# A change to a kernel

A Trainium2 kernel in raw Bass. Each change is traced through the code before it is run; then its result is given, and at the end why.

## The inputs

From the reference program:

~~~python
D_MODEL = 1024
BATCH = 1
SEQ = 512
DEPTH = 2
DEC_BATCH = 1
DEC_SEQ = 32
PAST_LEN = 256
CHUNK = 64
Q_BLOCK = 128
HEAD_DIM = 64
ROPE_THETA = 10000.0
NORM_EPS = 1e-6
NEG_INF = -1e30
POOL_WINDOWS = (2, 4, 8, 16)
POOL_GROUPS = len(POOL_WINDOWS)
POOL_DIM = D_MODEL // 2
POOL_GROUP_DIM = POOL_DIM // POOL_GROUPS
POOL_HIST = max(POOL_WINDOWS) - 1
DSA_HEADS = (D_MODEL // 2) // HEAD_DIM
DSA_KV_HEADS = 2
DSA_TOPK = 256
IDX_HEADS = 4
IDX_DIM = 64
SB_HEADS = (D_MODEL // 2) // HEAD_DIM
DIFF_HEADS = (D_MODEL // 2) // (2 * HEAD_DIM)
MOE_GROUPS = 4
MOE_EXPERTS_PER_GROUP = 4
MOE_EXPERTS = MOE_GROUPS * MOE_EXPERTS_PER_GROUP
MOE_TOPK_INNER = 2
MOE_HIDDEN = D_MODEL // 2
N_EVEN = (DEPTH + 1) // 2
N_ODD = DEPTH // 2
EVEN_WIDTHS = (POOL_DIM, DSA_HEADS * HEAD_DIM, DSA_KV_HEADS * HEAD_DIM, DSA_KV_HEADS * HEAD_DIM,
               IDX_HEADS * IDX_DIM, IDX_DIM, IDX_HEADS)
EVEN_IN = sum(EVEN_WIDTHS)
EVEN_MIX = POOL_DIM + DSA_HEADS * HEAD_DIM
~~~

The reference program's inputs, by name, type and shape:

~~~text
x_prompt: float32 [1, 512, 1024]
x_sample: float32 [1, 32, 1024]
cache_pool: float32 [1, 1, 15, 512]
cache_dsa_k: float32 [1, 1, 256, 2, 64]
cache_dsa_v: float32 [1, 1, 256, 2, 64]
cache_idx_k: float32 [1, 1, 256, 64]
cache_sb_k: float32 [1, 1, 256, 8, 64]
cache_sb_v: float32 [1, 1, 256, 8, 64]
cache_diff_k: float32 [1, 1, 256, 4, 2, 64]
cache_diff_v: float32 [1, 1, 256, 4, 128]
norm_mix: float32 [2, 1024]
norm_ffn: float32 [2, 1024]
norm_final: float32 [1024]
w_in_even: float32 [1, 1024, 1604]
w_pool: float32 [1, 4, 128, 128]
pool_scale: float32 [1, 512]
w_out_even: float32 [1, 1024, 1024]
w_in_odd: float32 [1, 1024, 3072]
diff_lambda: float32 [1, 4, 64]
diff_subln: float32 [1, 128]
w_out_odd: float32 [1, 1024, 1024]
moe_w_group: float32 [2, 1024, 4]
moe_b_group: float32 [2, 4]
moe_w_expert: float32 [2, 4, 1024, 4]
moe_b_expert: float32 [2, 4, 4]
moe_w1: float32 [2, 16, 1024, 512]
moe_w3: float32 [2, 16, 1024, 512]
moe_w2: float32 [2, 16, 512, 1024]
~~~

## The kernel

This version passes the check below. Parts that the changes do not touch are left out, as marked.

~~~python
import concourse.bass as bass
from concourse import mybir
from contextlib import ExitStack
F32 = mybir.dt.float32
U32 = mybir.dt.uint32
I32 = mybir.dt.int32
ALU = mybir.AluOpType
ACT = mybir.ActivationFunctionType
AX_X = mybir.AxisListType.X
P = 128
DM = 1024
KC = DM // P
SEQ, DEC, PAST = 512, 32, 256
NT = 5
ROWS = [P] * 4 + [DEC]
NTOK = SEQ + DEC
NKEY = SEQ + PAST + DEC
HD = 64
CHUNK = 64
HIST = 15
WINDOWS = (2, 4, 8, 16)
UEXT = HIST + SEQ + HIST + DEC
USAM = HIST + SEQ + HIST
PROMPT_SEL, SAMPLE_SEL = 128, 72
KIW = 68
NE = 16
FH = 512
CAP = 96
EPS = 1e-6
NEG = -1e30
TAKEN = -3e38
LAM_INIT = 0.8 - 0.6 * 0.7408182206817179
C_COS, C_SIN, C_ID, C_CHUNK, C_CAUSAL, C_RCNT, C_IOTA, C_TOKEN = 0, 160, 320, 448, 960, 1472, 1536, 1632
C_N = 1637
S_U, S_Q, S_KV = 0, 1, 2
SB_K, SB_V, SB_Q = 0, 1, 2
DF_K, DF_V, DF_Q = 4, 0, 1
OUT_EVEN, OUT_ODD = (0, 4), (2, 4)
W1, W3, W2 = (1, 3), (2, 5), (0, 4)
def tok(t):
    return slice(P * t, P * t + ROWS[t])
def keys_at(t):
    return (0, P * (t + 1), P * t) if t < 4 else (SEQ, PAST + DEC, SEQ + PAST)
def key_blocks(t):
    return [(b, P) for b in range(t + 1)] if t < 4 else [(4, P), (5, P), (6, DEC)]
def own_block(t):
    return t if t < 4 else 6
HEADS = {"dsa": 8, "sb": 8, "diff": 4}
LAG = {"dsa": 1, "sb": 2, "diff": 2}
TURN = {"dsa": "act", "sb": "dve", "diff": "act"}
def schedule(mech):
    steps = [("P", 0)]
    for t in range(NT):
        if t + 1 < NT:
            steps.append(("P", t + 1))
        if t > 0:
            steps.append(("O", t - 1))
        steps.append(("A", t))
        if mech == "dsa" and t < 4:
            steps.append(("U", t))
    return steps + [("O", NT - 1)]
def bank_plan():
    plan = []
    def norm(n):
        for t in range(NT):
            for j in range(2):
                plan.append((("xT", n, t, j), "dve"))
# ... lines 68 to 101 left out
    def project_out(layer):
        for t in range(NT):
            for j in range(2):
                plan.append((("y", layer, t, j), "dve"))
# ... lines 106 to 125 left out
def stream_kernel(nc, x_prompt, x_sample, cache_pool, cache_dsa_k, cache_dsa_v, cache_idx_k, cache_sb_k,
# ... lines 127 to 132 left out
    NB = 6
# ... lines 134 to 140 left out
    with ctx:
        def sb(name, shape, dt=F32):
            return ctx.enter_context(nc.sbuf_tensor(name, shape, dt))
        def sem(name):
            return ctx.enter_context(nc.semaphore(name))
        h = sb("h", [P, NT, DM])
        normed = sb("normed", [P, NT * DM])
        xT = sb("xT", [P, KC, NTOK])
        slot = sb("slot", [P, 6, 4096])
        const = sb("const", [P, C_N])
# ... lines 151 to 153 left out
        xn = normed[:, :].rearrange("p (t d) -> p t d", t=NT)
        mixT = normed[:, 0:8 * NTOK].rearrange("p (f n) -> p f n", f=8)
        spare = normed[:, 8 * NTOK:NT * DM]
        cos = const[:, C_COS:C_COS + 160].rearrange("p (t e) -> p t e", t=NT)
        sin = const[:, C_SIN:C_SIN + 160].rearrange("p (t e) -> p t e", t=NT)
# ... lines 159 to 188 left out
        def area(n):
            nonlocal at
            at += n
            return arena[:, at - n:at]
# ... lines 193 to 220 left out
        vodd = values.rearrange("p (b n) -> p b n", b=7)
        hid = arena[:, 0:4 * NTOK].rearrange("p (m n) -> p m n", m=4)
        silu = arena[:, 4 * NTOK:6 * NTOK].rearrange("p (r s n) -> p r s n", r=2, s=2)
        xg = arena[:, 0:3072].rearrange("p (r d) -> p r d", r=3)
        xgT = arena[:, 3072:4608].rearrange("p (r k n) -> p r k n", r=2, k=KC)
# ... lines 226 to 243 left out
        y_rows = arena[:, 9976:9986].bitcast(U32).rearrange("p (c t) -> p c t", c=2)
        most_int = arena[:, 9988:9989].bitcast(I32)
        junk = xT[:, 0:2, :].rearrange("p k n -> p (k n)")[:, 0:DM]
        fin = normed[:, :].rearrange("p (t d) -> p t d", t=NT)
# ... lines 248 to 251 left out
        bank = ctx.enter_context(nc.psum_tensor("bank", [P, 8, 512], F32))
        x_dram = [nc.dram_tensor(f"normed_rows{l}", [NTOK, DM], F32, kind="Internal").ap() for l in range(2)]
        y_dram = [nc.dram_tensor(f"expert_rows{l}", [NE * CAP, DM], F32, kind="Internal").ap()
# ... lines 255 to 273 left out
        std_ready = sem("std_ready")
        xn_ready = sem("xn_ready")
        zeros_set = sem("zeros_set")
        rope_out = sem("rope_out")
        index_ready = sem("index_ready")
        soft_ready = sem("soft_ready")
        tail_ready = sem("tail_ready")
        expo_in = sem("expo_in")
        exp_done = sem("exp_done")
        prob_ready = sem("prob_ready")
        osq_ready = sem("osq_ready")
        ors_ready = sem("ors_ready")
        sums_ready = sem("sums_ready")
        pooled_ready = sem("pooled_ready")
        lam_dots = sem("lam_dots")
        lam_exps = sem("lam_exps")
        out_rows = sem("out_rows")
        out_vals = sem("out_vals")
        out_pool = sem("out_pool")
        out_y = sem("out_y")
        route_in = sem("route_in")
        route_exp = sem("route_exp")
        moe_g = [sem(f"moe_g{l}") for l in range(2)]
        moe_u = [sem(f"moe_u{l}") for l in range(2)]
        moe_y = [sem(f"moe_y{l}") for l in range(2)]
        silu_done = [sem(f"silu_done{l}") for l in range(2)]
        hid_done = [sem(f"hid_done{l}") for l in range(2)]
        y_added = [sem(f"y_added{l}") for l in range(2)]
        x_stored = [sem(f"x_stored{l}") for l in range(2)]
        xg_in = [[sem(f"xg_in{l}{r}") for r in range(3)] for l in range(2)]
        xg_turned = [sem(f"xg_turned{l}") for l in range(2)]
        xgT_ready = [sem(f"xgT_ready{l}") for l in range(2)]
        up_done = [sem(f"up_done{l}") for l in range(2)]
        gsilu_done = [sem(f"gsilu_done{l}") for l in range(2)]
        ghid_done = [sem(f"ghid_done{l}") for l in range(2)]
        down_done = [sem(f"down_done{l}") for l in range(2)]
        yrow_ready = [sem(f"yrow_ready{l}") for l in range(2)]
        y_stored = [[sem(f"y_stored{l}{r}") for r in range(2)] for l in range(2)]
        picked_in = [[sem(f"picked_in{l}{t}") for t in range(NT)] for l in range(2)]
        lists_in = sem("lists_in")
        mask_ready = sem("mask_ready")
        experts_done = sem("experts_done")
        fin_ready = sem("fin_ready")
        act_step = sem("act_step")
        dve_step = sem("dve_step")
        pool_step = sem("pool_step")
        block = ctx.enter_context(nc.Block())
        def crowded(eng, l):
            taken(eng, ("list", l))
            return eng.value_load(most_int[0:1, 0:1], min_val=0, max_val=NTOK) > CAP
        def filled(eng, key):
            eng.wait_ge(bank_filled, number[key] + 1)
            return bank[:, number[key] % NB, :]
        def taken(eng, key):
            eng.wait_ge(bank_read[reader[key]], rank[key])
        MECHS = ("dsa", "sb", "diff")
        tiles_before = {m: NT * i for i, m in enumerate(MECHS)}
        heads_before = {"dsa": 0, "sb": 8 * NT, "diff": 16 * NT}
        maps_before = {"dsa": 0, "sb": 8 * NT, "diff": 16 * NT}
        scores_before = maps_before
        def head_no(mech, t, hd):
            return heads_before[mech] + t * HEADS[mech] + hd
        def map_no(mech, t, hd, c):
            n = 2 if mech == "diff" else 1
            return maps_before[mech] + (t * HEADS[mech] + hd) * n + c
        def rope_no(mech, t, part):
            return (0 if mech == "dsa" else 2 * NT) + 2 * t + part
        def rows2d(ap):
            return ap.rearrange("a b s g d -> (a b s) (g d)")
        @block.sync
        def _(sp):
            sp.dma_start(h[:, 0:4, :], x_prompt[0].rearrange("(t p) d -> p t d", p=P)).then_inc(x_in, 16)
            sp.dma_start(h[0:DEC, 4, :], x_sample[0]).then_inc(x_in, 16)
            sp.dma_start(const[:, :], constants).then_inc(const_in, 16)
            for n, g in enumerate((norm_mix[0], norm_ffn[0], norm_mix[1], norm_ffn[1])):
                sp.dma_start(g_norm[:, n, :], g.rearrange("(p k) -> p k", k=KC)).then_inc(small_in, 16)
            for f in range(1):
                sp.dma_start(slot[:, S_U, :].rearrange("p (k n) -> p k n", k=KC),
                             w_in_even[0].rearrange("(p k) n -> p k n", k=KC)[:, :, 0:512])\
                  .then_inc(slot_in[S_U], 16)
            sp.dma_start(histrow[0:HIST, :], cache_pool[0, 0]).then_inc(hist_in, 16)
            sp.dma_start(slot[:, S_KV, :].rearrange("p (k n) -> p k n", k=KC),
                         w_in_even[0].rearrange("(p k) n -> p k n", k=KC)[:, :, 1024:1536])\
              .then_inc(slot_in[S_KV], 16)
            sp.dma_start(kiw, w_in_even[0].rearrange("(p k) n -> p k n", k=KC)[:, :, 1536:1536 + KIW])\
              .then_inc(kiw_in, 16)
            sp.dma_start(slot[:, S_Q, :].rearrange("p (k n) -> p k n", k=KC),
                         w_in_even[0].rearrange("(p k) n -> p k n", k=KC)[:, :, 512:1024])\
              .then_inc(slot_in[S_Q], 16)
# ... lines 363 to 387 left out
            def w_out_load(w, slots, waits):
                for j in range(2):
                    waits[j]()
                    sp.dma_start(slot[:, slots[j], :].rearrange("p (k n) -> p k n", k=4),
                                 w[0].rearrange("(k p) n -> p k n", p=P)[:, 4 * j:4 * j + 4, :])\
                      .then_inc(slot_in[slots[j]], 16)
            w_out_load(w_out_even, OUT_EVEN, (lambda: sp.wait_ge(bank_filled, number[("us",)] + 1),
                                              lambda: None))
            def w13_load(l, e, par, first=None):
                for w, s in ((moe_w1, W1), (moe_w3, W3)):
                    if first:
                        first(s[par])
                    sp.dma_start(slot[:, s[par], :].rearrange("p (k n) -> p k n", k=KC),
                                 w[l, e].rearrange("(p k) n -> p k n", k=KC)).then_inc(w13_in[l][par], 16)
            def w2_load(l, e, par, first=None):
                if first:
                    first(W2[par])
                sp.dma_start(slot[:, W2[par], :].rearrange("p (k n) -> p k n", k=4),
                             moe_w2[l, e].rearrange("(k p) n -> p k n", p=P)).then_inc(w2_in[l][par], 16)
            def experts(l, first):
                for par in range(2):
                    w13_load(l, par, par, first)
                    w2_load(l, par, par, first)
                full = crowded(sp, l)
                with sp.If(full):
                    with sp.Fori(0, NE // 2 - 1) as i:
                        for par in range(2):
                            sp.wait_ge(moe_y[l], (2 * i + par + 1) * NT)
                            w13_load(l, 2 * i + 2 + par, par)
                            w2_load(l, 2 * i + 2 + par, par)
                    sp.wait_ge(moe_y[l], NE * NT)
                with sp.Else():
                    with sp.Fori(0, NE // 2 - 1) as i:
                        for par in range(2):
                            sp.wait_ge(up_done[l], 2 * i + par + 1)
                            w13_load(l, 2 * i + 2 + par, par)
                            sp.wait_ge(down_done[l], 2 * i + par + 1)
                            w2_load(l, 2 * i + 2 + par, par)
                    sp.wait_ge(down_done[l], NE)
            def mixer_left(layer, mech, freed):
                def wait(s):
                    key = freed.get(s)
                    sp.wait_ge(bank_filled, number[key] + 1)
                    if s in (3, 5):
                        sp.wait_ge(out_read, tiles_before[mech] + NT)
                        taken(sp, (mech, "oT", NT - 1))
                return wait
# ... lines 435 to 437 left out
            def odd_load(s, c, then):
                if then:
                    sp.wait_ge(bank_filled, number[then] + 1)
                sp.dma_start(slot[:, s, :].rearrange("p (k n) -> p k n", k=KC),
                             w_in_odd[0].rearrange("(p k) n -> p k n", k=KC)[:, :, 512 * c:512 * c + 512])\
                  .then_inc(slot_in[s], 16)
# ... lines 444 to 447 left out
            def cache_load(k, v, mech):
                for b in range(2):
                    src_k, src_v = k[0, 0, P * b:P * b + P], v[0, 0, P * b:P * b + P]
                    src_k = src_k.rearrange("p g d -> p (g d)") if mech == "sb" else \
                        src_k.rearrange("p g c d -> p (g c d)")
                    sp.dma_start(crow[:, b, :], src_k).then_inc(krow_in, 16)
                    sp.dma_start(vodd[:, 4 + b, :], src_v.rearrange("p g d -> p (g d)")).then_inc(vrow_in, 16)
# ... lines 455 to 458 left out
            def after_sb():
                sp.wait_ge(bank_filled, number[("sb", "q", 4)] + 1)
            def after_diff_k():
                sp.wait_ge(out_filled, head_no("sb", 4, 7) + 1)
                cache_load(cache_diff_k, cache_diff_v, "diff")
                sp.wait_ge(bank_filled, number[("diff", "k", 4)] + 1)
# ... lines 465 to 478 left out
        def _(pe):
            turn = [0]
            def fill(key):
                i = number[key]
                assert turn[0] == i, (key, plan[turn[0]])
                turn[0] += 1
                if i >= NB:
                    taken(pe, plan[i - NB][0])
                return bank[:, i % NB, :]
            def weights(s, n=KC):
                return slot[:, s, :].rearrange("p (k n) -> p k n", k=n)
            def turn_norm(n):
                for t in range(NT):
                    pe.wait_ge(xn_ready, NT * n + t + 1)
                    r = ROWS[t]
                    src = xn[0:r, t, :].rearrange("r (p k) -> r k p", k=KC)
                    for j in range(2):
                        b = fill(("xT", n, t, j))
                        for k in range(4):
                            last = nc.tensor.transpose(b[:, P * k:P * k + r], src[:, 4 * j + k, :],
                                                       ident[0:r, 0:r])
                        last.then_inc(bank_filled, 1)
            def xT_ready(n, t):
                taken(pe, ("xT", n, t, 1))
            def project(key, t, w, n):
                b = fill(key)
                for k in range(KC):
                    last = nc.tensor.matmul(b[0:ROWS[t], 0:n], xT[:, k, tok(t)], w[:, k, 0:n],
                                            start=(k == 0), stop=(k == KC - 1))
                last.then_inc(bank_filled, 1)
            def transposes(key, srcs, r):
                b = fill(key)
                for i, s in enumerate(srcs):
                    last = nc.tensor.transpose(b[0:s.shape[1], P * i:P * i + r], s, ident[0:r, 0:r])
                last.then_inc(bank_filled, 1)
# ... lines 514 to 526 left out
            for f in range(4):
                for k in range(KC):
                    last = nc.tensor.matmul(b[:, DEC * f:DEC * f + DEC], weights(S_U)[:, k, P * f:P * f + P],
                                            xT[:, k, SEQ:NTOK], start=(k == 0), stop=(k == KC - 1))
            last.then_inc(bank_filled, 1)
            b = fill(("hist",))
# ... lines 533 to 647 left out
            def step_O(mech, t):
                tile = tiles_before[mech] + t
                pe.wait_ge(out_read, tile + 1)
                r = ROWS[t]
                transposes((mech, "oT", t), [orow[0:r, tile % 2, P * i:P * i + P] for i in range(4)], r)
            def step_U(g):
                if g == 0:
                    pe.wait_ge(wpool_in, 16)
                pe.wait_ge(pooled_ready, g + 1)
                for key, rhs, n in ((("dsa", "a", g), pooled, SEQ), (("dsa", "as", g), pooled_s, DEC)):
                    b = fill(key)
                    nc.tensor.matmul(b[:, 0:n], wpool[:, g, :], rhs,
                                     start=True, stop=True).then_inc(bank_filled, 1)
            def attention(mech):
                for kind, t in schedule(mech):
                    if kind == "P":
                        step_P(mech, t)
                    elif kind == "A":
                        step_A(mech, t)
                    elif kind == "O":
                        step_O(mech, t)
                    else:
                        step_U(t)
            def slot_count(s, mech):
                loads = {"dsa": (0, 1, 2), "out0": (0, 4), "sb": (0, 1, 2), "diff": (4, 0, 1), "out1": (2, 4)}
                n = 0
                for name, slots in loads.items():
                    n += slots.count(s)
                    if name == mech:
                        return 16 * n
# ... lines 678 to 693 left out
            def router(l):
                b = fill(("router", l))
                for t in range(NT):
                    xT_ready(2 * l + 1, t)
                    for k in range(KC):
                        last = nc.tensor.matmul(b[0:ROWS[t], 20 * t:20 * t + 20], xT[:, k, tok(t)],
                                                w_router[:, l, k, :], start=(k == 0), stop=(k == KC - 1))
                last.then_inc(bank_filled, 1)
# ... lines 702 to 724 left out
            def experts(l):
                for who in ("act", "dve"):
                    pe.wait_ge(bank_read[who], max(rank[k] for k, v in plan[0:number[("list", l)] + 1]
                                                   if v == who))
                pe.wait_ge(out_read, NT if l == 0 else 3 * NT)
                full = crowded(pe, l)
                with pe.If(full):
                    all_tokens(l)
                with pe.Else():
                    own_tokens(l)
            def turn_rows(l, e, r3, par):
                pe.wait_ge(xg_in[l][r3], 16 * (e // 3) + 16)
                if e > 0:
                    pe.wait_ge(xgT_ready[l], e)
                for k in range(KC):
                    last = nc.tensor.transpose(bank[:, k // 4, CAP * (k % 4):CAP * (k % 4) + CAP],
                                               xg[0:CAP, r3, :].rearrange("r (p k) -> r k p", k=KC)[:, k, :],
                                               ident[0:CAP, 0:CAP])
                last.then_inc(xg_turned[l], 1)
            def up(l, e, par):
                pe.wait_ge(w13_in[l][par], 32 * (e // 2) + 32)
                pe.wait_ge(xgT_ready[l], e + 1)
                if e >= 2:
                    pe.wait_ge(ghid_done[l], e - 1)
                for w, b in ((W1, 2 + 2 * par), (W3, 3 + 2 * par)):
                    for m in range(4):
                        for k in range(KC):
                            last = nc.tensor.matmul(bank[:, b, CAP * m:CAP * m + CAP],
                                                    weights(w[par])[:, k, P * m:P * m + P],
                                                    xgT[:, par, k, :], start=(k == 0), stop=(k == KC - 1))
                last.then_inc(up_done[l], 1)
            def down(l, e, par):
                pe.wait_ge(w2_in[l][par], 16 * (e // 2) + 16)
                pe.wait_ge(ghid_done[l], e + 1)
                if e >= 1:
                    pe.wait_ge(yrow_ready[l], e)
                for j in range(2):
                    for m in range(4):
                        last = nc.tensor.matmul(bank[0:CAP, 6 + j, :], ghid[:, par, m, :],
                                                weights(W2[par], 4)[:, m, 512 * j:512 * j + 512],
                                                start=(m == 0), stop=(m == 3))
                last.then_inc(down_done[l], 1)
            def own_tokens(l):
                turn_rows(l, 0, 0, 0)
                for e in range(NE):
                    if e + 1 < NE:
                        turn_rows(l, e + 1, (e + 1) % 3, (e + 1) % 2)
                    up(l, e, e % 2)
                    if e > 0:
                        down(l, e - 1, (e - 1) % 2)
                down(l, NE - 1, (NE - 1) % 2)
            def all_tokens(l):
                with pe.Fori(0, NE // 2) as i:
                    for par in range(2):
                        expert_body(l, 2 * i + par, i, par)
            def expert_body(l, n, pairs, par):
                pe.wait_ge(w13_in[l][par], 32 * pairs + 32)
                pe.wait_ge(y_added[l], NT * n + 1)
                for m in range(4):
# ... lines 784 to 786 left out
                    for w, first, done in ((W1, 4 * (m % 2), moe_g[l]), (W3, 4 * (m % 2) + 2, moe_u[l])):
                        for k in range(KC):
                            for s in range(2):
                                last = nc.tensor.matmul(bank[:, first + s, 0:NTOK // 2],
                                                        weights(w[par])[:, k, P * m:P * m + P],
                                                        xT[:, k, NTOK // 2 * s:NTOK // 2 * (s + 1)],
                                                        start=(k == 0), stop=(k == KC - 1))
                        last.then_inc(done, 1)
# ... lines 795 to 820 left out
        def _(act):
            chain = [0]
            def link(ins):
                chain[0] += 1
                ins.then_inc(act_step, 1)
                act.wait_ge(act_step, chain[0])
            def copy_out(key, dst, src):
                return nc.scalar.copy(dst, src)
            def read(ins):
                ins.then_inc(bank_read["act"], 1)
            def norm(n):
                if n == 0:
                    act.wait_ge(zeros_set, 1)
                    act.wait_ge(x_in, 32)
                for t in range(NT):
                    if n in (1, 3):
                        taken(act, ("y", n // 2, t, 1))
                    if n in (2, 4) and t == 0:
                        act.wait_ge(experts_done, n // 2)
                    if n in (1, 3) and t == 0:
                        pass
                    r = ROWS[t]
                    nc.scalar.activation(junk[0:r, :], h[0:r, t, :], ACT.Square,
                                         accum_out=ssq[0:r, n, t:t + 1]).then_inc(squared, 1)
                    act.wait_ge(squared, NT * n + t + 1)
                act.wait_ge(mean_ready, n + 1)
                nc.scalar.activation(std[:, n, :], mean[:, n, :], ACT.Sqrt).then_inc(std_ready, 1)
# ... lines 848 to 944 left out
            def head_key(n):
                m, t, hd = heads[n]
                return (m, "pT", t, hd)
            def step_O(mech, t):
                r = ROWS[t]
                src = filled(act, (mech, "oT", t))[:, :].rearrange("p (f n) -> p f n", f=4)[:, :, 0:r]
                f = 0 if mech == "sb" else 4
                if mech == "diff":
                    if t == 0:
                        act.wait_ge(lam_exps, 2)
                    read(nc.scalar.activation(mixT[:, f:f + 4, tok(t)], src, ACT.Copy, scale=gain_out))
                else:
                    read(nc.scalar.copy(mixT[:, f:f + 4, tok(t)], src))
            def step_U(g):
                for key, lo_, hi_ in ((("dsa", "a", g), 0, SEQ), (("dsa", "as", g), SEQ, NTOK)):
                    b = filled(act, key)
                    read(nc.scalar.activation(mixT[:, g, lo_:hi_], b[:, 0:hi_ - lo_], ACT.Copy,
                                              scale=scale_pool[:, g:g + 1]))
            def attention(mech):
                for kind, t in schedule(mech):
                    if kind == "P":
                        step_P(mech, t)
                    elif kind == "A":
                        step_A(mech, t)
                    elif kind == "O":
                        step_O(mech, t)
                    else:
                        step_U(t)
            def router(l):
                act.wait_ge(route_in, l + 1)
                nc.scalar.activation(r_exp, r_arg, ACT.Exp).then_inc(route_exp, 1)
            def all_tokens(l):
                with act.Fori(0, NE // 2) as i:
                    for par in range(2):
                        n = 2 * i + par
                        for m in range(4):
                            act.wait_ge(moe_g[l], 4 * n + (m + 1))
                            if m >= 2:
                                act.wait_ge(hid_done[l], 4 * n + (m - 1))
                            nc.scalar.activation(silu[:, m % 2, :, :],
                                                 bank[:, 4 * (m % 2):4 * (m % 2) + 2, 0:NTOK // 2],
                                                 ACT.Silu).then_inc(silu_done[l], 1)
            def own_silu(l, e):
                act.wait_ge(up_done[l], e + 1)
                if e > 0:
                    act.wait_ge(ghid_done[l], e)
                nc.scalar.activation(gsilu, bank[:, 2 + 2 * (e % 2), 0:4 * CAP], ACT.Silu)\
                  .then_inc(gsilu_done[l], 1)
            def own_rows(l, e):
                act.wait_ge(down_done[l], e + 1)
                if e >= 2:
                    act.wait_ge(y_stored[l][e % 2], 16 * (e // 2))
                nc.scalar.copy(yrow[0:CAP, e % 2, :].rearrange("p (j n) -> p j n", j=2), bank[0:CAP, 6:8, :])\
                  .then_inc(yrow_ready[l], 1)
                act.wait_ge(yrow_ready[l], e + 1)
                act.dma_start(y_dram[l][CAP * e:CAP * e + CAP, :], yrow[0:CAP, e % 2, :])\
                   .then_inc(y_stored[l][e % 2], 16)
            def experts(l):
                for t in range(NT):
                    act.wait_ge(xn_ready, NT * (2 * l + 1) + t + 1)
                    act.dma_start(x_dram[l][P * t:P * t + ROWS[t], :], xn[0:ROWS[t], t, :])\
                       .then_inc(x_stored[l], 16)
                router(l)
                full = crowded(act, l)
                with act.If(full):
                    all_tokens(l)
                with act.Else():
                    for e in range(NE):
                        own_silu(l, e)
                        if e > 0:
                            own_rows(l, e - 1)
                    own_rows(l, NE - 1)
# ... lines 1017 to 1020 left out
            b = filled(act, ("us",))
            read(nc.scalar.copy(uT[:, :, USAM:UEXT], b[:, 0:4 * DEC].rearrange("p (f n) -> p f n", f=4)))
            b = filled(act, ("hist",))
            read(nc.scalar.copy(uT[:, :, HIST + SEQ:USAM],
                                b[:, 0:64].rearrange("p (f n) -> p f n", f=4)[:, :, 0:HIST]))
            for i, (key, dst) in enumerate(((("pool_p",), pool_p), (("pool_s",), pool_s))):
                b = filled(act, key)
                link_dst = (poolout, histrow)[i][0:HIST, :]
                chain[0] += 1
                read(nc.scalar.copy(link_dst, b[0:HIST, :]))
                act.wait_ge(bank_read["act"], rank[key])
                act.dma_start(dst[0, 0], link_dst).then_inc(out_pool, 16)
                chain[0] -= 1
            attention("dsa")
            norm(1)
            experts(0)
            act.wait_ge(lam_dots, 1)
            nc.scalar.activation(lam_exp, lam_dot, ACT.Exp).then_inc(lam_exps, 1)
            norm(2)
            attention("sb")
            attention("diff")
            norm(3)
            experts(1)
            norm(4)
        @block.vector
        def _(dve):
            chain = [0]
            tt = nc.vector.tensor_tensor
            def link(ins):
                chain[0] += 1
                ins.then_inc(dve_step, 1)
                dve.wait_ge(dve_step, chain[0])
            def read(ins, key):
                ins.then_inc(bank_read["dve"], 1)
                dve.wait_ge(bank_read["dve"], rank[key])
            link(nc.vector.memset(stats[:, :], 1.0))
            link(nc.vector.memset(logits, 0.0))
            nc.vector.memset(uT[:, :, 0:HIST], 0.0).then_inc(zeros_set, 1)
            def norm(n):
                dve.wait_ge(squared, NT * (n + 1))
                nc.vector.tensor_scalar(mean[:, n, :], ssq[:, n, :], 1.0 / DM, EPS, ALU.mult, ALU.add)\
                  .then_inc(mean_ready, 1)
                dve.wait_ge(std_ready, n + 1)
                link(nc.vector.reciprocal(rstd[:, n, :], std[:, n, :]))
                for t in range(NT):
                    r = ROWS[t]
                    if n < 4:
                        nc.vector.tensor_scalar(xn[0:r, t, :], h[0:r, t, :], rstd[0:r, n, t:t + 1], None,
                                                ALU.mult).then_inc(xn_ready, 1)
                    else:
                        if t == 0:
                            dve.wait_ge(gfin_in, 16)
                        nc.vector.scalar_tensor_tensor(out=fin[0:r, t, :], in0=h[0:r, t, :],
                                                       scalar=rstd[0:r, n, t:t + 1], in1=gfin[0:r, :],
                                                       op0=ALU.mult, op1=ALU.mult).then_inc(fin_ready, 1)
                if n == 4:
                    return
                for t in range(NT):
                    r = ROWS[t]
                    for j in range(2):
                        key = ("xT", n, t, j)
                        b = filled(dve, key)[:, :].rearrange("p (k n) -> p k n", k=4)[:, :, 0:r]
                        g = g_norm[:, n, 4 * j:4 * j + 4].unsqueeze(2).broadcast_to([P, 4, r])
                        read(tt(xT[:, 4 * j:4 * j + 4, tok(t)], b, g, ALU.mult), key)
            def rope_products(bank_ap, t, c, n, at_):
                r = ROWS[t]
                hd = n // HD
                x4 = bank_ap[0:r, c:c + n].rearrange("p (h s e) -> p h s e", s=2, e=32)
                for table, dst in ((cos, ropeA), (sin, ropeB)):
                    tab = table[0:r, t, :].unsqueeze(1).unsqueeze(1).broadcast_to([r, hd, 2, 32])
                    last = tt(dst[0:r, at_:at_ + n].rearrange("p (h s e) -> p h s e", s=2, e=32), x4, tab,
                              ALU.mult)
                return last
            def rope_free(mech, t, part):
                n = rope_no(mech, t, part)
                if n > 0:
                    dve.wait_ge(rope_out, n)
            def step_P(mech, t):
                r = ROWS[t]
# ... lines 1100 to 1133 left out
            def index(t):
# ... lines 1135 to 1138 left out
                for hd in range(4):
                    taken(dve, ("dsa", "ix", t, hd))
                    nc.vector.scalar_tensor_tensor(out=acc, in0=idxrel[0:r, 0:nk],
                                                   scalar=w_idx[0:r, t % 2, hd:hd + 1],
                                                   in1=adm if hd == 0 else acc, op0=ALU.mult, op1=ALU.add)\
                      .then_inc(index_ready, 1)
                    dve.wait_ge(index_ready, 4 * t + hd + 1)
                if t == 0:
                    link(nc.vector.tensor_copy(selected[0:r, 0, 0:nk], adm))
            def select_rounds(t, lo_, hi_):
                r, nk = ROWS[t], keys_at(t)[1]
                total = (PROMPT_SEL if t < 4 else SAMPLE_SEL) // 8
                acc = idxacc[0:r, 0:nk]
                for i in range(lo_, min(hi_, total)):
                    link(nc.vector.max(top8[0:r, :], acc))
                    link(nc.vector.match_replace(acc, top8[0:r, :], acc, TAKEN))
                    if i == total - 1:
                        link(nc.vector.tensor_scalar(selected[0:r, t % 2, 0:nk], acc, 2.0 * NEG, NEG,
                                                     ALU.is_ge, ALU.mult))
            def step_A(mech, t):
# ... lines 1159 to 1168 left out
                for step in range(HEADS[mech] + LAG[mech]):
                    hd = step
                    if hd < HEADS[mech]:
                        for c in range(2 if mech == "diff" else 1):
# ... lines 1173 to 1177 left out
                            if mech == "sb":
                                if m >= 2:
                                    dve.wait_ge(expo_in, m - 1)
                                read(nc.vector.scalar_tensor_tensor(out=sc, in0=b[0:r, 0:nk], scalar=0.125,
                                                                    in1=mask, op0=ALU.mult, op1=ALU.add), key)
                            else:
                                if m >= 2:
# ... lines 1185 to 1189 left out
                                read(nc.vector.tensor_tensor_reduce(sc, b[0:r, 0:nk], mask, -0.125, 3e38,
                                                                    ALU.add, ALU.min,
                                                                    least[0:r, lcol, 0:1]), key)
                        if mech == "dsa" and t + 1 < NT:
                            select_rounds(t + 1, 2 * hd, 2 * hd + 2)
                    hd = step - 1
                    if mech == "sb" and 0 <= hd < HEADS[mech]:
# ... lines 1197 to 1200 left out
                        link(nc.vector.scalar_tensor_tensor(out=lp, in0=sc, scalar=0.0, in1=lp, op0=ALU.max,
                                                            op1=ALU.add))
                        if m >= 2:
                            dve.wait_ge(expo_in, m - 1)
                        nc.vector.tensor_tensor_scan(tl[:, ::-1], lp[:, ::-1], lp[:, ::-1], 0.0, ALU.add,
                                                     ALU.bypass).then_inc(tail_ready, 1)
                    if mech == "diff" and 0 <= hd < HEADS[mech]:
# ... lines 1208 to 1238 left out
                else:
                    link(nc.vector.tensor_copy(o, out))
                    for hd in range(4):
                        sl = slice(P * hd, P * hd + P)
                        link(nc.vector.tensor_tensor_reduce(odd_junk[0:r, sl], o[:, sl], o[:, sl], 1.0, 0.0,
                                                            ALU.mult, ALU.add, osq[0:r, hd:hd + 1]))
                    nc.vector.tensor_scalar(oms[0:r, :], osq[0:r, :], 1.0 / P, EPS, ALU.mult, ALU.add)\
                      .then_inc(osq_ready, 1)
                    dve.wait_ge(ors_ready, t + 1)
# ... lines 1248 to 1278 left out
            def attention(mech):
                for kind, t in schedule(mech):
                    if kind == "P":
                        step_P(mech, t)
                    elif kind == "A":
                        step_A(mech, t)
                    elif kind == "U":
                        step_U(t)
            def add_out(layer):
                for t in range(NT):
                    for j in range(2):
                        key = ("y", layer, t, j)
                        b = filled(dve, key)
                        hh = h[0:ROWS[t], t, 512 * j:512 * j + 512]
                        read(tt(hh, b[0:ROWS[t], :], hh, ALU.add), key)
            def router(l):
                dve.wait_ge(out_rows, 16 * (2 * NT if l == 0 else 4 * NT))
# ... lines 1296 to 1298 left out
                tt(logits[:, 0:4, :], b[:, 0:80].rearrange("p (t n) -> p t n", t=4),
                   b_router[:, l, :].unsqueeze(1).broadcast_to([P, 4, 20]), ALU.add)
                read(tt(logits[0:DEC, 4, :], b[0:DEC, 80:100], b_router[0:DEC, l, :], ALU.add), key)
                def part(a, n):
                    return route[:, a:a + n * NT].rearrange("p (t n) -> p t n", t=NT)
# ... lines 1304 to 1310 left out
                def bc(x, n=4):
                    return x.broadcast_to([P, NT, n])
                def first_max(src, top, hot):
                    link(nc.vector.tensor_reduce(top[:, :, 0], src, AX_X, ALU.max))
                    link(tt(eq, src, bc(top), ALU.is_equal))
                    link(nc.vector.scalar_tensor_tensor(out=eq, in0=eq, scalar=-8.0, in1=js, op0=ALU.mult,
                                                        op1=ALU.add))
                    link(nc.vector.tensor_reduce(low[:, :, 0], eq, AX_X, ALU.min))
                    link(tt(hot, eq, bc(low), ALU.is_equal))
# ... lines 1320 to 1324 left out
                link(tt(ea4, le4, g_hot.unsqueeze(3).broadcast_to([P, NT, 4, 4]), ALU.mult))
                link(nc.vector.tensor_reduce(e_sel, ea4.rearrange("p t g j -> p t j g"), AX_X, ALU.add))
                first_max(e_sel, v1, hot1)
                link(nc.vector.scalar_tensor_tensor(out=e_sel, in0=hot1, scalar=-3e38, in1=e_sel,
                                                    op0=ALU.mult, op1=ALU.add))
                first_max(e_sel, v2, hot2)
                tt(x_arg, v2, v1, ALU.subtract).then_inc(route_in, 1)
# ... lines 1332 to 1337 left out
                link(nc.vector.memset(ones, 1.0))
                tt(mask.rearrange("p (t n) -> p t n", t=NT), chosen[:, 0], chosen[:, 1], ALU.add)\
                  .then_inc(mask_ready, 1)
                dve.wait_ge(route_exp, l + 1)
                link(nc.vector.tensor_reduce(gs[:, :, 0], g_exp, AX_X, ALU.add))
                link(nc.vector.scalar_tensor_tensor(out=w_2, in0=x_exp, scalar=1.0, in1=gs, op0=ALU.add,
                                                    op1=ALU.mult))
                link(nc.vector.reciprocal(w_1, w_2))
                link(tt(w_2, w_1, x_exp, ALU.mult))
                link(tt(hot1, hot1, bc(w_1), ALU.mult))
                link(tt(hot2, hot2, bc(w_2), ALU.mult))
                link(tt(hot1, hot1, hot2, ALU.add))
                g4 = gate.rearrange("p t (g j) -> p t g j", g=4)
                tt(g4, g_hot.unsqueeze(3).broadcast_to([P, NT, 4, 4]),
# ... lines 1352 to 1354 left out
            def lists(l):
# ... lines 1356 to 1359 left out
                link(nc.vector.memset(place, 0.0))
                nc.vector.tensor_scalar(place[:, 0:4 * NE], b[:, 0:4 * NE], -1.0, None, ALU.add)
                nc.vector.tensor_scalar(place[0:DEC, 4 * NE:], b[0:DEC, 4 * NE:5 * NE], -1.0, None, ALU.add)
                read(nc.vector.tensor_reduce(most, b[:, NT * NE:NT * NE + NE], AX_X, ALU.max), key)
                link(nc.vector.tensor_copy(most_int, most))
                iota = const[:, C_IOTA:C_IOTA + CAP]
                link(nc.vector.scalar_tensor_tensor(
                    out=spot3, in0=iota[:, 0:NE].unsqueeze(1).broadcast_to([P, NT, NE]), scalar=float(CAP),
                    in1=place3, op0=ALU.mult, op1=ALU.add))
                for c in range(2):
                    for src, dst in ((place3, place_c), (spot3, spot_c)):
                        link(tt(picked[:, c], chosen[:, c], src, ALU.mult))
                        link(nc.vector.tensor_reduce(dst[:, c, :], picked[:, c], AX_X, ALU.add))
                    link(tt(at_place[:, c], iota.unsqueeze(1).broadcast_to([P, NT, CAP]),
                            place_c[:, c, :].unsqueeze(2).broadcast_to([P, NT, CAP]), ALU.is_equal))
                    link(tt(token_at[:, c], chosen[:, c],
                            const[:, C_TOKEN:C_TOKEN + NT].unsqueeze(2).broadcast_to([P, NT, NE]), ALU.mult))
                nc.vector.tensor_copy(y_rows, spot_c).then_inc(lists_in, 1)
                key = ("list", l)
                b = filled(dve, key)
                read(nc.vector.tensor_copy(tokens_of[0:CAP, :], b[0:CAP, 0:NE]), key)
            def all_tokens(l):
                with dve.Fori(0, NE // 2) as i:
                    for par in range(2):
                        n = 2 * i + par
                        for m in range(4):
                            dve.wait_ge(silu_done[l], 4 * n + (m + 1))
                            dve.wait_ge(moe_u[l], 4 * n + (m + 1))
                            tt(hid[:, m, :].rearrange("p (s n) -> p s n", s=2), silu[:, m % 2, :, :],
                               bank[:, 4 * (m % 2) + 2:4 * (m % 2) + 4, 0:NTOK // 2], ALU.mult)\
                              .then_inc(hid_done[l], 1)
                        for t in range(NT):
                            r = ROWS[t]
                            dve.wait_ge(moe_y[l], NT * n + (t + 1))
                            hh = h[0:r, t, :].rearrange("p (j n) -> p j n", j=2)
                            nc.vector.scalar_tensor_tensor(
                                out=hh, in0=bank[0:r, 2 * (t % 4):2 * (t % 4) + 2, :],
                                scalar=gate[0:r, t, bass.ds(2 * i + par, 1)], in1=hh, op0=ALU.mult,
                                op1=ALU.add).then_inc(y_added[l], 1)
                        dve.wait_ge(y_added[l], NT * n + (NT + 1))
            def own_turned(l, e):
                dve.wait_ge(xg_turned[l], e + 1)
                if e >= 2:
                    dve.wait_ge(up_done[l], e - 1)
                g = g_norm[:, 2 * l + 1, :].rearrange("p (b k) -> p b k", b=2).unsqueeze(3)\
                    .broadcast_to([P, 2, 4, CAP])
                tt(xgT[:, e % 2].rearrange("p (b k) n -> p b k n", b=2),
                   bank[:, 0:2, 0:4 * CAP].rearrange("p b (k n) -> p b k n", k=4), g, ALU.mult)\
                  .then_inc(xgT_ready[l], 1)
            def own_hid(l, e):
                dve.wait_ge(gsilu_done[l], e + 1)
                if e >= 2:
                    dve.wait_ge(down_done[l], e - 1)
                tt(ghid[:, e % 2].rearrange("p m n -> p (m n)"), gsilu,
                   bank[:, 3 + 2 * (e % 2), 0:4 * CAP], ALU.mult).then_inc(ghid_done[l], 1)
            def own_tokens(l):
                own_turned(l, 0)
                for e in range(NE):
                    if e + 1 < NE:
                        own_turned(l, e + 1)
                    own_hid(l, e)
                w = [route[:, 250:255], route[:, 255:260]]
                for t in range(NT):
                    r = ROWS[t]
                    dve.wait_ge(picked_in[l][t], 32)
                    for c, y in ((0, first_y), (1, second_y)):
                        link(nc.vector.scalar_tensor_tensor(out=h[0:r, t, :], in0=y[0:r, t, :],
                                                            scalar=w[c][0:r, t:t + 1], in1=h[0:r, t, :],
                                                            op0=ALU.mult, op1=ALU.add))
            def experts(l):
                full = crowded(dve, l)
                with dve.If(full):
                    all_tokens(l)
                with dve.Else():
                    own_tokens(l)
                dve.sem_inc(experts_done, 1)
            dve.wait_ge(const_in, 16)
            dve.wait_ge(small_in, 16 * SMALL_LOADS)
            dots = lam_in.rearrange("p (a n) -> p a n", a=4)
            for i in range(2):
                link(nc.vector.tensor_tensor_reduce(lam_tmp, dots[:, 2 * i, :], dots[:, 2 * i + 1, :], 1.0, 0.0,
                                                    ALU.mult, ALU.add, lam_dot[:, i:i + 1]))
            nc.vector.tensor_scalar(gain_out, gain_diff, 1.0 - LAM_INIT, None, ALU.mult).then_inc(lam_dots, 1)
            norm(0)
            attention("dsa")
            add_out(0)
            norm(1)
            router(0)
            experts(0)
            dve.wait_ge(lam_exps, 1)
            link(tt(lam, lam_exp[:, 0:1], lam_exp[:, 1:2], ALU.subtract))
            nc.vector.tensor_scalar(lam, lam, LAM_INIT, None, ALU.add).then_inc(lam_exps, 1)
            dve.wait_ge(lam_exps, 2)
            norm(2)
            attention("sb")
            attention("diff")
            add_out(1)
            norm(3)
            router(1)
            experts(1)
            norm(4)
        @block.gpsimd
        def _(pool):
            chain = [0]
            def link(ins):
                chain[0] += 1
                ins.then_inc(pool_step, 1)
                pool.wait_ge(pool_step, chain[0])
            gtt = nc.gpsimd.tensor_tensor
            def rotate(dst, src_at, n, t, dup=False):
                r = ROWS[t]
                hd = n // HD
                a, b = (x[0:r, src_at:src_at + n].rearrange("p (h s e) -> p h s e", s=2, e=32)
                        for x in (ropeA, ropeB))
                for s, op in ((0, ALU.subtract), (1, ALU.add)):
                    x, y = a[:, :, s, :], b[:, :, 1 - s, :]
                    if dup:
# ... lines 1477 to 1536 left out
            def sums(g):
# ... lines 1538 to 1543 left out
                for i in range(g + 1):
                    dst = (sumA, sumB)[(g - i + g) % 2] if False else (sumA, sumB)[(g + (g - i)) % 2]
                    first = 2 * width - 1
                    if g >= 1:
                        pool.wait_ge(pooled_ready, g)
                    ins = gtt(dst[:, first:UEXT], src[:, first:UEXT], src[:, first - width:UEXT - width], ALU.add)
                    if i == g:
                        ins.then_inc(sums_ready, 1)
# ... lines 1552 to 1554 left out
            def own_tokens(l):
                pool.wait_ge(x_stored[l], 16 * NT)
                for e in range(NE):
                    if e >= 3:
                        pool.wait_ge(xg_turned[l], e - 2)
                    pool.indirect_dma_start(
                        out=xg[0:CAP, e % 3, :], out_offset=None, in_=x_dram[l],
                        in_offset=bass.IndirectOffsetOnAxis(tokens_of[0:CAP, e:e + 1], 0))\
                        .then_inc(xg_in[l][e % 3], 16)
                for r in range(2):
# ... lines 1565 to 1571 left out
            def experts(l):
                full = crowded(pool, l)
                with pool.If(full):
                    taken(pool, ("list", l))
                with pool.Else():
                    own_tokens(l)
# ... lines 1578 to 1588 left out
SMALL_LOADS = 4 + 2 + 2 * 5 + 2 * 2 + 1
_INS = ['x_prompt', 'x_sample', 'cache_pool', 'cache_dsa_k', 'cache_dsa_v', 'cache_idx_k', 'cache_sb_k',
# ... lines 1591 to 1593 left out
_OUTS = [(1, 512, 1024), (1, 32, 1024),
# ... lines 1595 to 1598 left out
def _constants():
# ... lines 1600 to 1613 left out
    for g, w in enumerate(WINDOWS):
        c[:, C_RCNT + 16 * g:C_RCNT + 16 * g + 16] = 1.0 / np.minimum(np.arange(16) + 1, w)
    c[:, C_IOTA:C_IOTA + CAP] = np.arange(CAP)
    c[:, C_TOKEN:C_TOKEN + NT] = P * np.arange(NT)[None, :] + p[:, None]
    return c
def kernel(**inputs):
# ... lines 1620 to 1628 left out
    for name, a in arrays.items():
        args.append(nc.dram_tensor(name, a.shape, _mybir.dt.from_np(a.dtype), kind="ExternalInput").ap())
    for i, shape in enumerate(_OUTS):
        args.append(nc.dram_tensor(f"out_{i}", shape, _mybir.dt.float32, kind="ExternalOutput").ap())
# ... lines 1633 to 1636 left out
~~~

## The check

Each version is built for the chip and then run in the instruction-level simulator with its race detector on. The run must end, and the outputs must be finite and agree with the reference within bounds. A version can fail by a data race, a semaphore race, a deadlock, NaN or inf, wrong values, a read of memory that it has not written, or a refusal by the build. The simulator fills memory that was never written with NaN and refuses most reads of bytes that still belong to an earlier tile.

## Change 1, to the kernel above

~~~diff
--- before.py
+++ after.py
@@ -310,6 +310,7 @@
         yrow_ready = [sem(f"yrow_ready{l}") for l in range(2)]
         y_stored = [[sem(f"y_stored{l}{r}") for r in range(2)] for l in range(2)]
         picked_in = [[sem(f"picked_in{l}{t}") for t in range(NT)] for l in range(2)]
+        own_added = [sem(f"own_added{l}") for l in range(2)]
         lists_in = sem("lists_in")
         mask_ready = sem("mask_ready")
         experts_done = sem("experts_done")
@@ -320,7 +321,7 @@
         block = ctx.enter_context(nc.Block())
         def crowded(eng, l):
             taken(eng, ("list", l))
-            return eng.value_load(most_int[0:1, 0:1], min_val=0, max_val=NTOK) > CAP
+            return eng.value_load(most_int[0:1, 0:1], min_val=0, max_val=NTOK) > 0
         def filled(eng, key):
             eng.wait_ge(bank_filled, number[key] + 1)
             return bank[:, number[key] % NB, :]
@@ -1423,9 +1424,10 @@
                     r = ROWS[t]
                     dve.wait_ge(picked_in[l][t], 32)
                     for c, y in ((0, first_y), (1, second_y)):
-                        link(nc.vector.scalar_tensor_tensor(out=h[0:r, t, :], in0=y[0:r, t, :],
-                                                            scalar=w[c][0:r, t:t + 1], in1=h[0:r, t, :],
-                                                            op0=ALU.mult, op1=ALU.add))
+                        nc.vector.scalar_tensor_tensor(out=h[0:r, t, :], in0=y[0:r, t, :],
+                                                       scalar=w[c][0:r, t:t + 1], in1=h[0:r, t, :],
+                                                       op0=ALU.mult, op1=ALU.add).then_inc(own_added[l], 1)
+                        dve.wait_ge(own_added[l], 2 * t + c + 1)
             def experts(l):
                 full = crowded(dve, l)
                 with dve.If(full):
~~~

### Trace

1. The hunks, in order.
 - Hunk 1 adds `own_added`, two semaphores, one per layer.
 - Hunk 2 turns `> CAP` (96) into `> 0` in `crowded`, which SP, PE, Activation, DVE and Pool all call.
 - Hunk 3, in DVE `own_tokens`, swaps `link(...)` (semaphore `dve_step`) for `.then_inc(own_added[l], 1)` and a wait. The operands `h`, `first_y`, `second_y` and `w` are unchanged.

2. Hunks 1 and 3. For t=0 the waits are 1 and 2, for t=2 they are 5 and 6, for t=4 they are 9 and 10. One increment precedes each wait, and DVE is the only writer, so the two adds on each `h` row stay ordered. `link` counts `chain[0]` while the code is built. A `link` inside an untaken `Else` would leave `dve_step` 10 short for the later waits, and the new semaphore removes that. The printed lines closing this are `.then_inc(own_added[l], 1)` and `2 * t + c + 1`.

3. Hunk 2. `most` is the maximum over experts of list counts. With 544 tokens, two choices each and 16 experts, the mean is 68, so some count exceeds 0 and `full` is true on every engine in both layers. All engines test one word, `most_int`, after `taken(eng, ("list", l))`. No engine goes a different way, and the `all_tokens` branch now runs.

4. Does the dense path hang?
 - PE waits `y_added >= NT*n + 1`: 1 at n=0, 41 at n=8, 76 at n=15. DVE adds 5 per expert and ends on `NT*n + 6`, which is 81 at n=15. This needs one initial increment. Its line is not printed (part of `router` is left out), but the PE and DVE formulas agree on it.
 - Activation waits `moe_g` 4n+m+1. For m=2 and 3 it also waits `hid_done` 4n+1 and 4n+2. DVE meets these from `silu_done` and `moe_u`.
 - SP at i=0 waits `moe_y` 5 and 10, at i=6 waits 65 and 70, then 80, against 16 × 5 = 80 increments.
 - Parts of `expert_body` are left out, and the printed counts close.

5. Are the dense buffers free? `hid` and `silu` take arena columns 0 to 3264, and `most_int` sits at 9988, clear of them. The banks reach 0 to 7. PE first waits for the `bank_read` ranks of both readers and `out_read` at NT or 3*NT. At an expert boundary DVE waits for `y_added`, which follows the matmuls that read `hid`, so `hid` is not overwritten early. No suspicion survives in the printed lines.

6. Which waits leave with the untaken `Else`? The Pool `Else` starts with `pool.wait_ge(x_stored[l], 16 * NT)`. Its match is Activation's `act.dma_start(x_dram[l][P * t:P * t + ROWS[t], :], xn[0:ROWS[t], t, :])`, still issued before the branch for all five tiles. The Pool `If` branch holds only `taken(pool, ("list", l))`. So is anything waiting for these five DMA reads of `xn`?

7. Follow the next write of those bytes. `xn` is a view of `normed`. After layer 0, DVE runs `norm(2)` and writes `nc.vector.tensor_scalar(xn[0:r, t, :], ...)`. Before it come `squared`, `mean_ready` and `std_ready` from Activation, which had waited for `experts_done`. That comes from `dve.sem_inc(experts_done, 1)`, after `y_added` 81. This chain runs through PE matmuls on `xT`, Activation Silu and DVE adds, and none consumes `x_stored`. Formerly the chain ran from `x_stored` through the Pool gather, `xg_in`, PE, `xgT_ready` and onward to DVE.

8. Does issue order on Activation's queue supply the missing order? No: the Trainium skill's DMA page says completion is known only from the full semaphore increment, and engine instructions issued after a DMA are not that signal. The intervening compute is long, but length is not an ordering. The same hole recurs in layer 1: `norm(4)` writes `fin`, another view of `normed`, after the `x_stored[1]` stores.

9. Could another printed line order it? `x_in`, `out_rows` and `rope_out` count other transfers, and `out_rows` is waited in the router for output stores. Tails of the SP and Pool programs are left out. Among printed lines only the Pool `Else` names `x_stored` in a wait.

10. Remaining place: Activation's `own_rows` waits go with the `Else` too, but so do the `yrow` stores and picks they protect. That closes.

11. Weighing. Counts, banks and arena in the dense path close. The store of `xn` to `x_dram` against the next norm's write of `normed` has no ordering in the printed lines, in both layers and on every schedule. Values would probably be right, since the stores finish long before, so the forecast is that the race detector reports a data race on `normed` at `norm(2)`. An unseen wait could still cover it.

Verdict before the run: it fails with a data race (chance of passing: 33 in 100).

### Result

The version failed with a data race.

~~~text
RaceCondition: Single-core race (core 0)
WRITE(normed) without proper synchronization with prior op READ(normed) that updates x_stored0 to 16, but this WRITE only waited on x_stored0 >= 0. The prior op is SDMA packets on HWDGE queue of Activation (qActDynamicHW) engines 0,1,2,3,4,5,6,7,8,9,10,11,12,13,14,15 (#2 on engine 0).
Prior Instruction I-6988 : ACT DMACopy wait:S[xn_ready]>=6 out=[dt.float32@normed_rows0_set:[[1024, 128], [1, 1024]]] in=[dt.float32@normed_set:[[5120, 128], [1, 1024]]] queue=qActDynamicHW mode=Copy oob_is_err=True cce_op=AluOpType.bypass single_packet=False ant_dge_precooked=True  update:S[x_stored0]+=16
Current Instruction I-9249 : DVE TensorScalarPtr wait:S[dve_step]>=189 out=[dt.float32@normed_set:[[5120, 128], [1, 1024]]] in=[dt.float32@h_set:[[5120, 128], [1, 1024]], dt.float32@stats_set+85:[[640, 128], [1, 1]]] op0=AluOpType.mult reverse0=False op1=AluOpType.bypass reverse1=False apply_transpose=False is_tensor_scalar_addr=False is_scalar_tensor_tensor=False is_tensor_tensor_scan=False negate_second_output=False  update:S[xn_ready]++1
~~~

## Trying a fix

Steps 6 to 8 found this fault: I-6988 is Activation's store from `xn`, raising `x_stored0` by 16, and I-9249 is the DVE write of `xn` in `norm(2)`, ordered only by `x_stored0 >= 0`. A repair needs DVE to wait for all 80 in the dense branch, for both layers.

~~~diff
--- before.py
+++ after.py
@@ -1433,4 +1433,5 @@
                 with dve.If(full):
                     all_tokens(l)
+                    dve.wait_ge(x_stored[l], 16 * NT)
                 with dve.Else():
                     own_tokens(l)
~~~

Five stores raise `x_stored[l]` by 16 each, so 80 is reached and includes every read of `xn`. Activation issues them before its branch, so DVE cannot deadlock on them. The wait precedes `experts_done`, `norm(2)` and, in layer 1, `norm(4)`. The remaining risk is another ordering lost with the `Else`, above all between Pool's load of `most_int` and a later arena write, or a count in a left-out line. A pass is more likely than not. Chance of passing: 72 in 100.

The patched version passed the check.

The pass confirms that waiting for 80 in the dense branch removes the reported race. The wait stands in layer 1 too, where no run reported a race; the patched version was not run on a chip. It cures the fault by a real order. The wait need not be on DVE, as the try has it: one on Activation before it raises `std_ready` would also order the write (not run). As it stands before `experts_done`, Activation's `norm(2)` and `norm(4)` squares also follow the stores, though they write no `normed`. With `> 0` the `own_added` lines never execute, so no run tested them.

## Why change 1 failed

The Trainium skill's DMA page gives the rule: only the full completion count means that all of a DMA's data has landed; the message says that this write only waited on `x_stored0 >= 0`. Before the change, `pool.wait_ge(x_stored[l], 16 * NT)` headed the chain of gather, `xg_in`, PE transposes, `xg_turned` and DVE.

On a chip a late store would spoil only `x_dram` rows. The only printed reader is Pool's gather in the branch not taken, so by the printed code only the checker objects (not run).

The trace in hindsight. The forecast was right, and for the right cause. Steps 6 and 7 decided it: the lost Pool wait, then the `norm(2)` write to the same bytes. Two slips stand in step 7. It lists `mean_ready` as coming from Activation, but DVE's own `tensor_scalar` increments it and Activation waits for it. The other is "`xg_in`, PE, `xgT_ready` and onward to DVE": PE signals DVE by `xg_turned`, while `xgT_ready` is incremented by DVE. Step 9 has a slip too: it lists `rope_out` among counts of transfers, but `dve.wait_ge(rope_out, n)` counts in steps of one, so it is no DMA count.

Step 4 leaned on an unprinted initial `y_added` increment, and step 9 on the left-out tails. The failing run settles that no unseen wait on `x_stored0` covered the write. The patched version runs the dense path to the end, which settles the counts in step 4. The layer 1 gap in step 8 was not reported by the failing run. The patched version waits there too.

To carry over. When a change forces one side of a branch, list the waits on the other side. For each DMA issued before the branch, find what still waits for its completion, directly or through other semaphores, before an engine rewrites its source buffer, or before its destination is read or rewritten.
